# Adaptive block with differential attention, recurrent and spatial-gating branches, layer norm

A Trainium2 kernel in Tile, and a series of changes to it. Each change is traced through the code, then its result is given.

The kernel splits most of its large fp32 operands into high and low parts and runs each slice of an `mm3` product as three TensorE matmuls into two `acc` or three `big` PSUM slots. Weights stream through `w_dma`, `w_conv` and `w_next` in the order of the `want` calls, using three `raw` and four `w` slots. Attention loops over 32 query tiles with `scores`, `softmax`, `combine`, `transp` and `values`, while `todo` units and queued `chores` prepare later heads in between. Head outputs gather in `ob`, are gated by `ob_gate`, and then the recurrent and spatial-gating branches add into `macc` before the output projection and layer norm. `manual_schedule` names the tensor engine; data dependencies and tile slots order the work between engines.

## The kernel

This version passes the check below.

~~~python
from contextlib import ExitStack
import numpy as np
import concourse.bass as bass
import concourse.tile as tile
from concourse import mybir
from concourse.masks import make_identity
from concourse._compat import with_exitstack
F32 = mybir.dt.float32
F32R = mybir.dt.float32r
AF = mybir.ActivationFunctionType
ALU = mybir.AluOpType
PSUM = bass.MemoryType.PSUM
P = 128
D = 1024
KT = 8
T = 512
TC = 256
TA = T + TC
H = 8
CW = 256
ALPHA = 2.0 ** 0.25
EPS = 1e-5
@with_exitstack
def block_kernel(ctx, tc, x, c, cctx_in, c_ctx, w_ada, b_ada, w_in, b_in, conv_w, conv_b,
                 lru_wa, lru_ba, lru_wx, lru_bx, lru_lambda, diff_lambda, diff_norm_g,
                 sgu_ln_g, sgu_ln_b, sgu_w, sgu_b, w_branch, w_out, ln_g, ln_b,
                 rope_c, rope_s, out):
    nc = tc.nc
    V, S, G, PE = nc.vector, nc.scalar, nc.gpsimd, nc.tensor
    def f(ap):
        return ap.bitcast(F32)
    ctx.enter_context(tc.manual_schedule(engines={nc.tensor.engine}))
    cp = ctx.enter_context(tc.tile_pool(name="cp", bufs=1))
    gp = ctx.enter_context(tc.tile_pool(name="gp", bufs=1))
    wp = ctx.enter_context(tc.tile_pool(name="wp", bufs=2))
    acc = ctx.enter_context(tc.tile_pool(name="acc", bufs=2, space=PSUM))
    big = ctx.enter_context(tc.tile_pool(name="big", bufs=3, space=PSUM))
    def acc_t(name):
        return acc.tile([P, 512], F32, tag="acc", name=name)
    def big_t(name):
        return big.tile([P, 1024], F32, tag="big", name=name)
    def split(dst_h, dst_l, src):
        S.copy(dst_h, src)
        V.tensor_tensor(dst_l, src, f(dst_h), ALU.subtract)
    def mm3(ps, A, B, asl, bsl, first=True, last=True):
        n = len(asl)
        for i in range(n):
            ah, al = A[0][asl[i]], A[1][asl[i]]
            bh, bl = B[0][bsl[i]], B[1][bsl[i]]
            PE.matmul(ps, ah, bh, start=(first and i == 0), stop=False)
            PE.matmul(ps, ah, bl, start=False, stop=False)
            PE.matmul(ps, al, bh, start=False, stop=(last and i == n - 1))
    def proj_cm(ps, W, X, n0, n1, ks=range(KT)):
        mm3(ps, W, X, [np.s_[:, k, :] for k in ks], [np.s_[:, k, n0:n1] for k in ks],
            0 in ks, KT - 1 in ks)
    def proj_tm(ps, X, tt, W, ks=range(KT)):
        mm3(ps, X, W, [np.s_[:, k, tt * P:(tt + 1) * P] for k in ks],
            [np.s_[:, k, :] for k in ks], 0 in ks, KT - 1 in ks)
    reqs, pieces, raws, parts = [], [], {}, {}
    state = {"dma": 0, "conv": 0, "use": 0, "alloc": 0, "lo": G}
    def want(kind, src, c0):
        i = len(reqs)
        reqs.append((kind, src, c0, 1 if kind == "cm" else 2))
        pieces.extend([(i, 0)] if kind == "cm" else [(i, 0), (i, 1)])
    def w_dma():
        if state["dma"] >= len(pieces):
            return
        i, part = pieces[state["dma"]]
        kind, src, c0, _ = reqs[i]
        if kind == "cm":
            raw = wp.tile([P, KT, P], F32, tag="raw", bufs=3, name=f"raw{i}")
            nc.sync.dma_start(raw, src[:, c0:c0 + P].rearrange("(k p) c -> p k c", p=P))
        else:
            raw = wp.tile([P, KT // 2, CW], F32, tag="raw", bufs=3, name=f"raw{i}_{part}")
            nc.sync.dma_start(raw, src[part * 512:part * 512 + 512, c0:c0 + CW]
                              .rearrange("(k p) c -> p k c", p=P))
        raws[state["dma"]] = raw
        state["dma"] += 1
    def w_conv():
        j = state["conv"]
        i, part = pieces[j]
        kind = reqs[i][0]
        if kind == "cm":
            t = wp.tile([P, 2, KT, P], F32R, tag="w", bufs=4, name=f"w{i}")
            parts[i] = (t[:, 0], t[:, 1])
            h, l = parts[i]
        else:
            if part == 0:
                parts[i] = tuple(wp.tile([P, KT, CW], F32R, tag="w", bufs=4, name=f"w{i}{n}")
                                 for n in "hl")
            h, l = (t[:, 4 * part:4 * part + 4] for t in parts[i])
        if part == 0:
            state["alloc"] += reqs[i][3]
        S.copy(h, raws[j])
        state["lo"].tensor_tensor(l, raws[j], f(h), ALU.subtract)
        state["conv"] += 1
        w_dma()
    def pump(n=1):
        for _ in range(n):
            if state["conv"] >= len(pieces):
                return
            i, part = pieces[state["conv"]]
            held = sum(r[3] for r in reqs[:max(state["use"] - 1, 0)])
            if part == 0 and state["alloc"] + reqs[i][3] - held > 4:
                return
            w_conv()
    def w_next():
        i = state["use"]
        state["use"] += 1
        while state["conv"] < len(pieces) and pieces[state["conv"]][0] <= i:
            w_conv()
        return parts[i]
    win = w_in[0]
    def want_qk(h):
        want("cm", win, 3 * D + h * P)
        want("cm", win, 2 * D + h * P)
    def want_v(p):
        want("tm", win, 4 * D + p * CW)
    def want_gb(h):
        want("cm", win, 5 * D + h * P)
    plan = [("gb", 0, 0), ("gb", 1, 0), ("qk", 2, 3), ("v", 1, 5.5), ("qk", 3, 7), ("qk", 4, 11),
            ("v", 2, 13.5), ("qk", 5, 15), ("qk", 6, 19), ("v", 3, 21.5), ("qk", 7, 23), ("gb", 2, 0),
            ("gb", 3, 0), ("gb", 4, 0), ("gb", 5, 0), ("gb", 6, 31), ("gb", 7, 32)]
    want_qk(0)
    want_qk(1)
    want_v(0)
    for kind, i, _ in plan:
        {"qk": want_qk, "v": want_v, "gb": want_gb}[kind](i)
    want("cm", win, 0)
    for g in range(8):
        if g < 7:
            want("cm", win, (g + 1) * P)
        want("cm", win, 10 * D + g * P)
        want("cm", w_branch[0, 1], g * P)
    for g in range(8):
        want("cm", win, D + g * P)
    for j in range(4):
        want("tm", win, 7 * D + j * CW)
    for g in range(8):
        want("cm", win, 9 * D + g * P)
        want("cm", w_branch[0, 0], g * P)
    for j in range(4):
        want("tm", win, 6 * D + j * CW)
    for g in range(8):
        want("cm", win, 8 * D + g * P)
    for g in range(8):
        want("cm", win, 11 * D + g * P)
    for g in range(8):
        want("cm", w_branch[0, 2], g * P)
    for j in range(4):
        want("tm", w_out[0], j * CW)
    ident = cp.tile([P, P], F32, name="ident")
    make_identity(nc, ident)
    ones = cp.tile([P, P], F32, name="ones")
    V.memset(ones, 1.0 / P)
    epst = cp.tile([P, 1], F32, name="epst")
    V.memset(epst, EPS)
    tiny = cp.tile([P, 1], F32, name="tiny")
    V.memset(tiny, 2.0 ** -100)
    sc16 = cp.tile([P, 16], F32, name="sc16")
    colA = cp.tile([P, P], F32, name="colA")
    colB = cp.tile([P, P], F32, name="colB")
    colC = cp.tile([P, P], F32, name="colC")
    mods = cp.tile([P, 4, KT], F32, name="mods")
    gcol = cp.tile([P, 1], F32, name="gcol")
    nlam = cp.tile([P, 1], F32, name="nlam")
    lam1 = cp.tile([P, 1], F32, name="lam1")
    vbias = cp.tile([P, 8], F32, name="vbias")
    n8sp = cp.tile([P, 16], F32, name="n8sp")
    p8sp = cp.tile([P, 16], F32, name="p8sp")
    xh = gp.tile([P, 2, KT, T], F32R, tag="x", name="xhl")
    X = (xh[:, 0], xh[:, 1])
    chl = gp.tile([P, 2, KT, TC], F32R, tag="c", name="chl")
    C = (chl[:, 0], chl[:, 1])
    def bcol(t):
        return colC[:, t:t + 1]
    pre = {}
    with tc.tile_pool(name="hd", bufs=1) as hd:
        xtok = hd.tile([P, 4, D], F32, name="xtok")
        ctok = hd.tile([P, 2, D], F32, name="ctok")
        rowA = hd.tile([P, P], F32, name="rowA")
        V.memset(rowA, 0.0)
        nc.sync.dma_start(rowA[0:8, :], c[0].rearrange("(k p) -> k p", p=P))
        nc.sync.dma_start(rowA[8:16, :], c_ctx.rearrange("(k p) -> k p", p=P))
        nc.sync.dma_start(rowA[16:40, :], b_ada[0].rearrange("(k p) -> k p", p=P))
        w32 = hd.tile([P, KT, 32], F32, name="w32")
        V.memset(w32, 0.0)
        rowB = hd.tile([P, P], F32, name="rowB")
        rowC = hd.tile([P, P], F32, name="rowC")
        V.memset(rowB, 0.0)
        V.memset(rowC, 0.0)
        dl = hd.tile([P, 4, 64], F32, name="dl")
        adaw = {}
        def load_ada(r):
            for c0 in (256 * r, 1024 + 256 * r):
                adaw[c0] = hd.tile([P, KT, 256], F32, tag="ada", bufs=6, name=f"ada{c0}")
            n = KT // 2 if r == 0 else KT
            for k0 in range(0, KT, n):
                for c0 in (256 * r, 1024 + 256 * r):
                    nc.sync.dma_start(adaw[c0][:, k0:k0 + n],
                                      w_ada[0][k0 * P:(k0 + n) * P, c0:c0 + 256]
                                      .rearrange("(k p) c -> p k c", p=P))
        def load_x(r):
            cs = slice(256 * r, 256 * r + 256)
            nc.sync.dma_start(xtok[:, :, cs], x[0].rearrange("(t p) d -> p t d", p=P)[:, :, cs])
        def load_c(r):
            cs = slice(256 * r, 256 * r + 256)
            nc.sync.dma_start(ctok[:, :, cs],
                              cctx_in[0].rearrange("(t p) d -> p t d", p=P)[:, :, cs])
        load_x(0)
        load_ada(0)
        w_dma()
        w_dma()
        load_c(0)
        load_x(1)
        load_ada(1)
        w_dma()
        w_conv()
        w_conv()
        load_c(1)
        load_x(2)
        load_ada(2)
        load_c(2)
        load_x(3)
        load_c(3)
        tb = big_t("tcolA")
        PE.transpose(tb[:, 0:P], rowA, ident)
        V.tensor_copy(colA, tb[:, 0:P])
        sg = hd.tile([P, 16], F32, name="sg16")
        S.activation(sg, colA[:, 0:16], AF.Sigmoid)
        V.tensor_tensor(sc16, sg, colA[:, 0:16], ALU.mult)
        V.tensor_copy(w32[:, :, 0], sc16[:, 0:8])
        V.tensor_copy(w32[:, :, 1], sc16[:, 8:16])
        adas = {}
        def ada_mm(r):
            ps = acc_t(f"ada{r}")
            for k in range(KT):
                for j in range(4):
                    c0 = 256 * r + (1024 if j >= 2 else 0)
                    PE.matmul(ps[32 * j:32 * j + 32, 0:P], w32[:, k, :],
                              adaw[c0][:, k, (j % 2) * P:(j % 2) * P + P],
                              start=(k == 0), stop=(k == KT - 1), tile_position=(0, 32 * j))
            sb = hd.tile([P, P], F32, tag="adas", bufs=2, name=f"adas{r}")
            V.tensor_copy(sb, ps[:, 0:P])
            adas[r] = sb
        def ada_cols(r):
            tp = acc_t(f"adat{r}")
            PE.transpose(tp[:, 0:P], adas[r], ident)
            tv = tp[:, 0:P].rearrange("p (t j i) -> p t j i", t=2, j=2)
            for i in range(2):
                for sc in range(2):
                    o = 16 + 8 * sc + 2 * r
                    V.scalar_tensor_tensor(mods[:, 2 * i + sc, 2 * r:2 * r + 2], tv[:, sc, :, i],
                                           float(sc), colA[:, o:o + 2], op0=ALU.add, op1=ALU.add)
        def to_cm(r, i):
            tok, n = ((xtok, T), (ctok, TC))[i]
            tps = [big_t(f"x{i}_0")] if r == 0 else [acc_t(f"x{i}_{r}{j}") for j in range(2 - i)]
            pss = []
            for j in range(2):
                k = 2 * r + j
                ps = tps[j][:, 0:n] if len(tps) == 2 else tps[0][:, j * n:j * n + n]
                for tt in range(n // P):
                    PE.transpose(ps[:, tt * P:(tt + 1) * P], tok[:, tt, k * P:(k + 1) * P], ident)
                pss.append(ps)
            return pss
        def modulate(r, i, pss):
            dst, n = ((xh, T), (chl, TC))[i]
            for j in range(2):
                k = 2 * r + j
                xm = hd.tile([P, n], F32, tag=f"xm{i}", bufs=2, name=f"xm{i}_{k}")
                V.tensor_scalar(xm, pss[j], mods[:, 2 * i + 1, k:k + 1], mods[:, 2 * i, k:k + 1],
                                op0=ALU.mult, op1=ALU.add)
                S.copy(dst[:, 0, k, :], xm)
                (V if i == 0 else G).tensor_tensor(dst[:, 1, k, :], xm, f(dst[:, 0, k, :]),
                                                   ALU.subtract)
        x0 = to_cm(0, 0)
        ada_mm(0)
        ada_cols(0)
        load_ada(3)
        bi = b_in[0].rearrange("(k p) -> k p", p=P)
        nc.sync.dma_start(rowC[0:96, :], bi)
        nc.sync.dma_start(rowB[104:105, :], diff_norm_g)
        nc.sync.dma_start(dl, diff_lambda[0].rearrange("r d -> (r d)").partition_broadcast(P))
        nc.sync.dma_start(rowB[72:88, :], lru_lambda[0].rearrange("d (k p) -> (d k) p", p=P))
        nc.sync.dma_start(rowB[0:32, :], conv_w[0].rearrange("j (k p) -> (j k) p", p=P))
        nc.sync.dma_start(rowB[32:40, :], conv_b[0].rearrange("(k p) -> k p", p=P))
        nc.sync.dma_start(rowB[40:56, :], lru_ba[0].rearrange("d (k p) -> (d k) p", p=P))
        nc.sync.dma_start(rowB[56:72, :], lru_bx[0].rearrange("d (k p) -> (d k) p", p=P))
        nc.sync.dma_start(rowB[88:96, :], sgu_b[0])
        modulate(0, 0, x0)
        modulate(0, 1, to_cm(0, 1))
        state["use"] = 4
        bks = [big_t(f"pre{i}") for i in range(3)]
        for h in range(2):
            pre["k", h], pre["q", h] = bks[h][:, 0:512], bks[h][:, 512:1024]
            pre["kc", h] = bks[2][:, 512 * h:512 * h + TC]
        for r in range(4):
            ks = range(2 * r, 2 * r + 2)
            proj_cm(pre["k", 0], parts[0], X, 0, T, ks)
            proj_cm(pre["q", 0], parts[1], X, 0, T, ks)
            if r == 3:
                proj_cm(pre["kc", 0], parts[0], C, 0, TC, ks)
            else:
                ada_mm(r + 1)
            if r == 0:
                w_conv()
                w_conv()
            proj_cm(pre["k", 1], parts[2], X, 0, T, ks)
            if r < 3:
                ada_cols(r + 1)
                modulate(r + 1, 0, to_cm(r + 1, 0))
            proj_cm(pre["q", 1], parts[3], X, 0, T, ks)
            if r < 3:
                modulate(r + 1, 1, to_cm(r + 1, 1))
            if r < 3:
                proj_cm(pre["kc", 0], parts[0], C, 0, TC, ks)
            proj_cm(pre["kc", 1], parts[2], C, 0, TC, ks)
        w_conv()
        w_conv()
        tb = acc_t("tcolB")
        PE.transpose(tb[:, 0:P], rowC, ident)
        PE.transpose(tb[:, P:2 * P], rowB, ident)
        V.tensor_copy(colC, tb[:, 0:P])
        V.tensor_copy(colB, tb[:, P:2 * P])
        pr = hd.tile([P, 2, 64], F32, name="pr")
        V.tensor_tensor(pr, dl[:, 0:4:2, :], dl[:, 1:4:2, :], ALU.mult)
        l2 = hd.tile([P, 2], F32, name="l2")
        V.tensor_reduce(l2, pr, mybir.AxisListType.X, ALU.add)
        e2 = hd.tile([P, 2], F32, name="e2")
        S.preload_act_table_set("natural_log_exp_and_others")
        S.activation(e2, l2, AF.Exp)
        V.scalar_tensor_tensor(nlam, e2[:, 1:2], -(0.8 - 0.6), e2[:, 0:1], op0=ALU.add,
                               op1=ALU.subtract)
        V.tensor_scalar(lam1, nlam, 1.0, None, op0=ALU.add)
        V.tensor_scalar(vbias, colC[:, 32:40], lam1, None, op0=ALU.mult)
        V.tensor_scalar(gcol, colB[:, 104:105], 1.0 - (0.8 - 0.6), None, op0=ALU.mult)
    sp16 = {n: cp.tile([P, 16], F32, name="sp" + n) for n in ("ab", "mx", "y", "z", "z2", "q")}
    def softplus():
        lam = colB[:, 72:88]
        ab, mx, y, z, z2, q = (sp16[n] for n in ("ab", "mx", "y", "z", "z2", "q"))
        ops = [lambda: V.tensor_scalar(ab, lam, -1.0, None, op0=ALU.mult),
               lambda: V.tensor_scalar(mx, ab, 0.0, None, op0=ALU.max),
               lambda: V.tensor_tensor(ab, ab, lam, ALU.max),
               lambda: S.activation(y, ab, AF.Exp, scale=-1.0),
               lambda: V.tensor_scalar(z, y, 2.0, None, op0=ALU.add),
               lambda: V.reciprocal(z, z),
               lambda: V.tensor_tensor(z, z, y, ALU.mult),
               lambda: V.tensor_tensor(z2, z, z, ALU.mult),
               lambda: V.memset(q, 2.0 / 19)]
        for n in range(17, 0, -2):
            ops.append(lambda: V.tensor_tensor(q, q, z2, ALU.mult))
            ops.append(lambda n=n: V.tensor_scalar(q, q, 2.0 / n, None, op0=ALU.add))
        ops += [lambda: V.tensor_tensor(q, q, z, ALU.mult),
                lambda: V.tensor_tensor(q, q, mx, ALU.add),
                lambda: V.tensor_scalar(p8sp, q, 8.0, None, op0=ALU.mult),
                lambda: V.tensor_scalar(n8sp, q, -8.0, None, op0=ALU.mult)]
        for fn in ops:
            chore(0.08, "softplus", fn)
    ob = gp.tile([P, H, T], F32, tag="h", name="ob")
    shmask = [(i + 16) % 32 for i in range(32)]
    at = tc.alloc_tile_pool(name="at", bufs=1, reuse_waits="tile")
    ropc = at.tile([P, T], F32, name="ropc")
    rops = at.tile([P, T], F32, name="rops")
    nc.sync.dma_start(ropc, rope_c)
    nc.sync.dma_start(rops, rope_s)
    vhl, qds, kds, sbs = {}, {}, {}, {}
    chores = []
    def chore(cost, tag, fn):
        chores.append((cost, tag, fn))
    turn = [None]
    def drain(budget):
        while chores and budget > 0:
            tags = []
            for _, t, _ in chores:
                if t not in tags:
                    tags.append(t)
            tag = tags[1] if len(tags) > 1 and turn[0] == tags[0] else tags[0]
            j = next(j for j, ch in enumerate(chores) if ch[1] == tag)
            cost, turn[0], fn = chores.pop(j)
            budget -= cost
            fn()
    def drain_tag(tag):
        while any(t == tag for _, t, _ in chores):
            drain(0.01)
    zq = []
    def z_evac(ps, b, name):
        if name in ("k1", "q1"):
            z = ob[:, 6 + (name == "q1"), :]
            S.activation(z, ps, AF.Identity, bias=b)
            return z
        if len(zq) >= 2:
            drain_tag(zq.pop(0))
        z = at.tile([P, T], F32, tag="z", bufs=2, name="z" + name)
        S.activation(z, ps, AF.Identity, bias=b)
        zq.append(name)
        return z
    def rope(z, name):
        t = {}
        def c0():
            t[0] = at.tile([P, T], F32, tag="t1", bufs=2, name="t1" + name)
            V.stream_shuffle(t[0], z, shmask)
            G.tensor_tensor(z, z, ropc, ALU.mult)
        chore(0.6, name, c0)
        chore(0.6, name, lambda: V.tensor_tensor(t[0], t[0], rops, ALU.mult))
        chore(0.6, name, lambda: V.tensor_tensor(z, z, t[0], ALU.add))
    def q_evac(h, ps):
        n = f"q{h}"
        z = z_evac(ps, bcol(16 + h), n)
        rope(z, n)
        qd = at.tile([P, 4, T], F32R, tag="qd", bufs=2, name="qd" + n)
        qds[h] = qd
        def hi():
            for m in range(2):
                a = slice(64 * m, 64 * m + 64)
                if h < 2:
                    S.mul(qd[a, 2 * m, :], z[a], 0.125)
                else:
                    V.tensor_scalar(qd[a, 2 * m, :], z[a], 0.125, None, op0=ALU.mult)
        def fin(m):
            a, b = slice(64 * m, 64 * m + 64), slice(64 - 64 * m, 128 - 64 * m)
            V.scalar_tensor_tensor(qd[a, 2 * m + 1, :], z[a], 0.125, f(qd[a, 2 * m, :]),
                                   op0=ALU.mult, op1=ALU.subtract)
            G.dma_start(qd[b, 2 * m:2 * m + 2, :], qd[a, 2 * m:2 * m + 2, :])
        chore(0.7, n, hi)
        chore(0.6, n, lambda: fin(0))
        chore(0.6, n, lambda: fin(1))
    def k_split(n, kd, z, sl):
        def hi():
            for m in range(2):
                a = slice(64 * m, 64 * m + 64)
                if n[1:] in "01":
                    S.copy(kd[a, m, sl], z[a])
                else:
                    V.tensor_copy(kd[a, m, sl], z[a])
        def lo(m):
            a, b = slice(64 * m, 64 * m + 64), slice(64 - 64 * m, 128 - 64 * m)
            V.tensor_tensor(kd[b, m, sl], z[a], f(kd[a, m, sl]), ALU.subtract)
        w = (sl.stop - sl.start) / 960
        chore(w + 0.15, n, hi)
        chore(w + 0.07, n, lambda: lo(0))
        chore(w + 0.07, n, lambda: lo(1))
    def k_evac(h, ps):
        n = f"k{h}"
        z = z_evac(ps, bcol(24 + h), n)
        rope(z, n)
        kds[h] = at.tile([P, 2, TA], F32R, tag="kd", bufs=2, name="kd" + n)
        k_split(n, kds[h], z, slice(0, T))
    def kc_evac(h, ps):
        drain_tag(f"c{h - 1}")
        zc = at.tile([P, TC], F32, tag="zc", bufs=1, name=f"zc{h}")
        S.activation(zc, ps, AF.Identity, bias=bcol(24 + h))
        k_split(f"c{h}", kds[h], zc, slice(T, TA))
    def v_alloc(p):
        for h in (2 * p, 2 * p + 1):
            vhl[h] = (at.tile([P, 6, P], F32R, tag="vh", bufs=3, name=f"vh{h}"),
                      at.tile([P, 6, P], F32R, tag="vl", bufs=3, name=f"vl{h}"))
    def v_evac(p, tt, ps):
        for hh in range(2):
            vh, vl = vhl[2 * p + hh]
            split(vh[:, tt, :], vl[:, tt, :], ps[:, hh * P:(hh + 1) * P])
    def v_group(p, W, tt):
        if p == 0 and 2 <= tt < 5:
            ps = big_t(f"v{p}_{tt}")
        else:
            ps = acc_t(f"v{p}_{tt}")
        if tt < 4:
            proj_tm(ps[:, 0:CW], X, tt, W)
        else:
            proj_tm(ps[:, 0:CW], C, tt - 4, W)
        pump()
        v_evac(p, tt, ps[:, 0:CW])
    def ob_gate(h):
        G.tensor_tensor(ob[:, h, :], ob[:, h, :], sbs[h], ALU.mult)
    done = set()
    def units(kind, i):
        W = {}
        if kind == "qk":
            def u0():
                W[0] = w_next()
                ps = acc_t(f"k{i}")
                proj_cm(ps, W[0], X, 0, T)
                pump()
                k_evac(i, ps)
            def u1():
                ps = acc_t(f"kc{i}")
                proj_cm(ps[:, 0:TC], W[0], C, 0, TC)
                pump()
                kc_evac(i, ps[:, 0:TC])
            def u2():
                ps = acc_t(f"q{i}")
                proj_cm(ps, w_next(), X, 0, T)
                pump()
                q_evac(i, ps)
            return [(5.2, u0), (2.6, u1), (5.2, u2)]
        if kind == "v":
            def mk(tt):
                def u():
                    if tt == 0:
                        vhl["w", i] = w_next()
                        v_alloc(i)
                    v_group(i, vhl["w", i], tt)
                return u
            return [(2.6, mk(tt)) for tt in range(6)]
        def u():
            ps = acc_t(f"gb{i}")
            proj_cm(ps, w_next(), X, 0, T)
            pump()
            sg = at.tile([P, T], F32, tag="sg", bufs=3, name=f"sgb{i}")
            S.activation(sg, ps, AF.Sigmoid, bias=bcol(40 + i))
            V.scalar_tensor_tensor(sg, ps, bcol(40 + i), sg, op0=ALU.add, op1=ALU.mult)
            sbs[i] = sg
            if i in done:
                ob_gate(i)
            S.preload_act_table_set("natural_log_exp_and_others")
        return [(5.2, u)]
    for h in range(2):
        k_evac(h, pre["k", h])
        q_evac(h, pre["q", h])
        kc_evac(h, pre["kc", h])
        if h == 0:
            drain(3)
    state["lo"] = G
    for _, u in units("v", 0):
        u()
        drain(2.0)
    es, sms, wts = {}, {}, {}
    def scores(i):
        h, qt = divmod(i, 4)
        for t in (f"q{h}", f"k{h}", f"c{h}"):
            drain_tag(t)
        qs = slice(qt * P, (qt + 1) * P)
        sps = []
        for m in range(2):
            sp = big_t(f"s{i}_{m}")
            for sl in (slice(0, 512), slice(512, TA)):
                for j in range(2):
                    PE.matmul(sp[:, sl], qds[h][:, 2 * m + j, qs], kds[h][:, m, sl],
                              start=(j == 0), stop=(j == 1))
            sps.append(sp)
        return sps
    def softmax(i, sps):
        sm = at.tile([P, 2], F32, tag="sm", bufs=2, name=f"sm{i}")
        mxn = at.tile([P, 2], F32, tag="mxn", bufs=2, name=f"mxn{i}")
        es[i] = []
        for m in range(2):
            V.tensor_reduce(mxn[:, m:m + 1], sps[m][:, 0:TA], mybir.AxisListType.X, ALU.max,
                            negate=True)
            e = sps[1][:, 0:TA]
            if m == 0:
                e = at.tile([P, TA], F32, tag="e0", bufs=2, name=f"e0_{i}")
            S.activation(e, sps[m][:, 0:TA], AF.Exp, bias=mxn[:, m:m + 1], accum_out=sm[:, m:m + 1])
            es[i].append(e)
        V.reciprocal(sm[:, 0:1], sm[:, 0:1])
        S.mul(es[i][0], es[i][0], sm[:, 0:1])
        sms[i] = sm
    def combine(i):
        sm, (e0, e1) = sms[i], es[i]
        V.reciprocal(sm[:, 1:2], sm[:, 1:2])
        V.tensor_tensor(sm[:, 1:2], sm[:, 1:2], nlam, ALU.mult)
        V.scalar_tensor_tensor(e0, e1, sm[:, 1:2], e0, op0=ALU.mult, op1=ALU.add)
    def transp(i):
        tp = big_t(f"t{i}")
        for kt in range(6):
            PE.transpose(tp[:, kt * P:(kt + 1) * P], es[i][0][:, kt * P:(kt + 1) * P], ident)
        return tp
    def wt_split(i, tp):
        h, qt = divmod(i, 4)
        if qt == 0:
            wts[h] = (at.tile([P, 6, T], F32R, tag="wth", name=f"wth{h}"),
                      at.tile([P, 6, T], F32R, tag="wtl", name=f"wtl{h}"))
        qs = slice(qt * P, (qt + 1) * P)
        split(wts[h][0][:, :, qs], wts[h][1][:, :, qs],
              tp[:, 0:TA].rearrange("p (k q) -> p k q", k=6))
    def values(h):
        ps = acc_t(f"o{h}")
        ix = [np.s_[:, kt, :] for kt in range(6)]
        mm3(ps, vhl[h], wts[h], ix, ix)
        sq = at.tile([P, T], F32, tag="sg", bufs=3, name=f"sq{h}")
        S.activation(sq, ps, AF.Square, bias=vbias[:, h:h + 1])
        V.tensor_scalar(ob[:, h, :], ps, vbias[:, h:h + 1], gcol, op0=ALU.add, op1=ALU.mult)
        return sq
    def rms(h, sq):
        pm = acc_t(f"ms{h}")
        PE.matmul(pm, ones, sq, start=True, stop=True)
        S.activation(sq, pm, AF.Ln, bias=epst)
        S.activation(sq, sq, AF.Exp, scale=-0.5)
        G.tensor_tensor(ob[:, h, :], ob[:, h, :], sq, ALU.mult)
        done.add(h)
        if h in sbs:
            ob_gate(h)
    def after_scores(i, sqs):
        h, qt = divmod(i, 4)
        if qt == 0 and h > 0:
            sqs.append((h - 1, values(h - 1)))
        wt_split(i, transp(i))
    def finish(sqs):
        while sqs:
            rms(*sqs.pop(0))
    sqs = []
    todo = [(t, e, u) for kind, j, e in plan for t, u in units(kind, j)]
    pace, spent = 6.0, 0.0
    todo.pop(0)[2]()
    for i in range(4 * H):
        softmax(i, scores(i))
        drain(1.6)
        combine(i)
        spent = max(spent, pace * (i - 0.5))
        n = 0
        while n == 0 or (todo and spent < pace * (i + 1) - 2.5 and i + 0.5 >= todo[0][1]):
            if todo and i + 0.5 * (n > 0) >= todo[0][1]:
                t, _, u = todo.pop(0)
                spent += t
                u()
            if n == 0:
                if i > 0:
                    after_scores(i - 1, sqs)
                drain(2.5)
            else:
                finish(sqs)
                drain(1.0)
            n += 1
        finish(sqs)
        if i == 20:
            softplus()
        pump()
    drain(99)
    while len(todo) > 1:
        todo.pop(0)[2]()
    after_scores(31, sqs)
    todo.pop(0)[2]()
    sqs.append((7, values(7)))
    ps0 = acc_t("xa0")
    W = w_next()
    proj_cm(ps0, W, X, 0, T)
    pump()
    finish(sqs)
    ps1 = acc_t("xac0")
    proj_cm(ps1[:, 0:TC], W, C, 0, TC)
    at.release()
    g2 = ctx.enter_context(tc.tile_pool(name="g2", bufs=1, reuse_waits="tile"))
    hs = g2.tile([P, 2, KT, T], F32R, tag="hs", name="hsB")
    ha = g2.tile([P, H, T], F32, tag="h2", name="ha")
    HS = (hs[:, 0], hs[:, 1])
    lr = tc.alloc_tile_pool(name="lr", bufs=1, reuse_waits="tile")
    NJ = T + 2 + TC
    lraw, lws, xcs, xhl2, RIA = {}, {}, {}, {}, {}
    def lru_dma(g):
        wl = lr.tile([P, 4, P], F32, tag="lw", bufs=1, name=f"lw{g}")
        for j, w in enumerate((lru_wa, lru_wx)):
            nc.sync.dma_start(wl[:, j:4:2, :], w[0, :, g].rearrange("d p q -> p d q"))
        lraw[g] = wl
    def lru_w(g):
        lwh = lr.tile([P, 4, P], F32R, tag="lwh", bufs=1, name=f"lwh{g}")
        lwl = lr.tile([P, 4, P], F32R, tag="lwl", bufs=1, name=f"lwl{g}")
        S.copy(lwh, lraw[g])
        G.tensor_tensor(lwl, lraw[g], f(lwh), ALU.subtract)
        lws[g] = (lwh, lwl)
        if g < 7:
            lru_dma(g + 1)
    pad = lr.tile([P, 773], F32, name="pad")
    for a, b in ((0, 2), (514, 516), (772, 773)):
        V.memset(pad[:, a:b], 0.0)
    def conv_in(g, ps0, ps1):
        V.tensor_scalar(pad[:, 2:514], ps0, bcol(g), None, op0=ALU.add)
        V.tensor_scalar(pad[:, 516:772], ps1[:, 0:TC], bcol(g), None, op0=ALU.add)
    def conv(g):
        xc = lr.tile([P, NJ], F32, tag="xc", bufs=2, name=f"xc{g}")
        V.tensor_scalar(xc, pad[:, 0:NJ], colB[:, g:g + 1], colB[:, 32 + g:33 + g],
                        op0=ALU.mult, op1=ALU.add)
        for jj in range(1, 4):
            V.scalar_tensor_tensor(xc, pad[:, jj:jj + NJ], colB[:, 8 * jj + g:8 * jj + g + 1], xc,
                                   op0=ALU.mult, op1=ALU.add)
        xcs[g] = xc
    def conv_split(g):
        xch = lr.tile([P, NJ], F32R, tag="xch", bufs=1, name=f"xch{g}")
        xcl = lr.tile([P, NJ], F32R, tag="xcl", bufs=1, name=f"xcl{g}")
        S.copy(xch, xcs[g])
        G.tensor_tensor(xcl, xcs[g], f(xch), ALU.subtract)
        xhl2[g] = (xch, xcl)
    def blockdiag(g):
        RI = []
        for d in range(2):
            for w, bc in ((0, 40), (1, 56)):
                ps = big_t(f"ri{g}{d}{w}")
                for sl in (slice(0, 512), slice(512, NJ)):
                    mm3(ps[:, sl], lws[g], xhl2[g], [np.s_[:, 2 * d + w, :]], [np.s_[:, sl]])
                t = lr.tile([P, NJ], F32, tag=f"ri{w}", bufs=2, name=f"rt{g}{d}{w}")
                S.activation(t, ps[:, 0:NJ], AF.Sigmoid,
                             bias=colB[:, bc + 8 * d + g:bc + 8 * d + g + 1])
                RI.append(t)
        R, I = [RI[0], RI[2]], [RI[1], RI[3]]
        A = []
        for d in range(2):
            G.tensor_tensor(I[d], I[d], xcs[g], ALU.mult)
        for d in range(2):
            a = lr.tile([P, NJ], F32, tag="a", bufs=2, name=f"a{g}{d}")
            S.activation(a, R[d], AF.Exp, scale=n8sp[:, 8 * d + g:8 * d + g + 1])
            A.append(a)
            S.activation(R[d], R[d], AF.Tanh, scale=p8sp[:, 8 * d + g:8 * d + g + 1])
        for d in range(2):
            a2 = lr.tile([P, NJ], F32, tag="a2", bufs=1, name=f"a2{g}{d}")
            S.activation(a2, A[d], AF.Square)
            V.scalar_tensor_tensor(R[d], a2, 1.0, R[d], op0=ALU.add, op1=ALU.mult)
        RIA[g] = (R, I, A)
    def lru_sqrt(g):
        for r in RIA[g][0]:
            S.activation(r, r, AF.Sqrt, bias=tiny)
    def lru_scan(g):
        R, I, A = RIA[g]
        for d in range(2):
            a, bt, h = A[d], I[d], R[d]
            V.tensor_tensor(bt, bt, h, ALU.mult)
            if d == 0:
                V.tensor_tensor_scan(h[:, 514:770], a[:, 514:770], bt[:, 514:770], 0.0,
                                     ALU.mult, ALU.add)
                V.tensor_tensor_scan(ha[:, g, :], a[:, 0:512], bt[:, 0:512],
                                     h[:, 769:770], ALU.mult, ALU.add)
            else:
                V.tensor_tensor_scan(h[:, 514:770][:, ::-1], a[:, 514:770][:, ::-1],
                                     bt[:, 514:770][:, ::-1], 0.0, ALU.mult, ALU.add)
                V.tensor_tensor_scan(h[:, 0:512][:, ::-1], a[:, 0:512][:, ::-1],
                                     bt[:, 0:512][:, ::-1], h[:, 514:515], ALU.mult, ALU.add)
                V.tensor_tensor(ha[:, g, :], ha[:, g, :], h[:, 0:512], ALU.add)
    lru_dma(0)
    conv_in(0, ps0, ps1)
    conv(0)
    lru_w(0)
    conv_split(0)
    macc = None
    for g in range(8):
        if g < 7:
            W = w_next()
            ps0 = acc_t(f"xa{g + 1}")
            proj_cm(ps0, W, X, 0, T)
            pump()
            ps1 = acc_t(f"xac{g + 1}")
            proj_cm(ps1[:, 0:TC], W, C, 0, TC)
            pump()
            conv_in(g + 1, ps0, ps1)
        if g > 0:
            lru_scan(g - 1)
        if g < 7:
            conv(g + 1)
        if g == 0:
            for h in range(8):
                split(hs[:, 0, h, :], hs[:, 1, h, :], ob[:, h, :])
            macc = gp.tile([P, KT, T], F32, tag="h", name="macc")
        ps = acc_t(f"gt1{g}")
        proj_cm(ps, w_next(), X, 0, T)
        pump()
        sgm = lr.tile([P, T], F32, tag="sgm", bufs=1, name=f"sgm1{g}")
        S.activation(sgm, ps, AF.Sigmoid, bias=bcol(80 + g))
        blockdiag(g)
        if g < 7:
            lru_w(g + 1)
            conv_split(g + 1)
        ps = acc_t(f"y1{g}")
        proj_cm(ps, w_next(), HS, 0, T)
        pump()
        V.tensor_tensor(macc[:, g, :], ps, sgm, ALU.mult)
        lru_sqrt(g)
    ps0 = acc_t("ga0")
    proj_cm(ps0, w_next(), X, 0, T)
    pump()
    lru_scan(7)
    lr.release()
    state["lo"] = V
    sp = tc.alloc_tile_pool(name="sp", bufs=1, reuse_waits="tile")
    def silu_gate(col0, hsrc, hset, name, ps=None, before=None):
        for g in range(8):
            if ps is None:
                ps = acc_t(f"{name}{g}")
                proj_cm(ps, w_next(), X, 0, T)
                pump()
            if before is not None:
                before(g)
            sg = sp.tile([P, T], F32, tag="sg", bufs=2, name=f"sg{name}{g}")
            b = bcol(col0 * 8 + g)
            S.activation(sg, ps, AF.Sigmoid, bias=b)
            V.scalar_tensor_tensor(sg, ps, b, sg, op0=ALU.add, op1=ALU.mult)
            V.tensor_tensor(sg, sg, hsrc(g), ALU.mult)
            split(hset[:, 0, g, :], hset[:, 1, g, :], sg)
            ps = None
    hsA = g2.tile([P, 2, KT, T], F32R, tag="hs", name="hsA")
    silu_gate(1, lambda g: ha[:, g, :], hsA, "ga", ps=ps0)
    def bcast(src, name):
        t = sp.tile([P, D], F32, tag="bc", bufs=2, name=name)
        nc.sync.dma_start(t, src.partition_broadcast(P))
        return t
    def proj_tokens(dst, bias, name):
        for j in range(4):
            W = w_next()
            for tt in range(4):
                ps = acc_t(f"{name}{j}_{tt}")
                proj_tm(ps[:, 0:CW], X, tt, W)
                pump()
                V.tensor_tensor(dst[:, tt, j * CW:(j + 1) * CW], ps[:, 0:CW],
                                bias[:, j * CW:(j + 1) * CW], ALU.add)
    vz = sp.tile([P, 4, D], F32, name="vz")
    proj_tokens(vz, bcast(b_in[0, 7 * D:8 * D], "bvv"), "sv")
    lg = bcast(sgu_ln_g[0], "lg")
    lb = bcast(sgu_ln_b[0], "lb")
    mv = sp.tile([P, 4, 2], F32, name="mv")
    rs = sp.tile([P, 4], F32, name="rs")
    def ln_stats():
        for tt in range(4):
            st = sp.tile([P, 2, 6], F32, tag="st", bufs=2, name=f"st{tt}")
            for i in range(2):
                V.bn_stats(st[:, i, :], vz[:, tt, i * 512:(i + 1) * 512])
            V.bn_aggr(mv[:, tt, :], st)
        S.activation(rs, mv[:, :, 1], AF.Sqrt, bias=epst)
        V.reciprocal(rs, rs)
    def ln_apply(tt):
        V.tensor_scalar(vz[:, tt, :], vz[:, tt, :], mv[:, tt, 0:1], rs[:, tt:tt + 1],
                        op0=ALU.subtract, op1=ALU.mult)
        V.tensor_tensor(vz[:, tt, :], vz[:, tt, :], lg, ALU.mult)
        V.tensor_tensor(vz[:, tt, :], vz[:, tt, :], lb, ALU.add)
    wss = []
    wsall = sp.tile([P, 8, P], F32, name="wsall")
    nc.sync.dma_start(wsall, sgu_w[0].rearrange("g p q -> p g q"))
    def sgu_w_prep(g):
        ws = wsall[:, g, :]
        tp = big_t(f"wst{g}")
        PE.transpose(tp[:, 0:P], ws, ident)
        wsh = sp.tile([P, P], F32R, tag=f"wsh{g}", name=f"wsh{g}")
        wsl = sp.tile([P, P], F32R, tag=f"wsl{g}", name=f"wsl{g}")
        split(wsh, wsl, tp[:, 0:P])
        wss.append((wsh, wsl))
    ln_stats()
    for g in range(8):
        ps = acc_t(f"gt0{g}")
        proj_cm(ps, w_next(), X, 0, T)
        pump()
        sgm = sp.tile([P, T], F32, tag="sg", bufs=2, name=f"sgm0{g}")
        S.activation(sgm, ps, AF.Sigmoid, bias=bcol(72 + g))
        ps = acc_t(f"y0{g}")
        proj_cm(ps, w_next(), (hsA[:, 0], hsA[:, 1]), 0, T)
        pump()
        V.tensor_tensor(sgm, ps, sgm, ALU.mult)
        V.tensor_tensor(macc[:, g, :], macc[:, g, :], sgm, ALU.add)
        if g % 2 == 0:
            ln_apply(g // 2)
        sgu_w_prep(g)
    u = gp.tile([P, 4, D], F32, tag="c", name="u")
    proj_tokens(u, bcast(b_in[0, 6 * D:7 * D], "bu"), "u")
    def sgu_mm(g):
        vnh = sp.tile([P, 4, P], F32R, tag="vnh", bufs=1, name=f"vnh{g}")
        vnl = sp.tile([P, 4, P], F32R, tag="vnl", bufs=1, name=f"vnl{g}")
        gs = slice(g * P, (g + 1) * P)
        split(vnh, vnl, vz[:, :, gs])
        ps = big_t(f"sgu{g}")[:, 0:T].rearrange("p (n c) -> p n c", n=4)
        mm3(ps, wss[g], (vnh, vnl), [np.s_[:, :]], [np.s_[:, :, :]])
        V.scalar_tensor_tensor(u[:, :, gs], ps, colB[:, 88 + g:89 + g], u[:, :, gs], op0=ALU.add,
                               op1=ALU.mult)
    sut = {}
    def su_before(g):
        if g < 7:
            sgu_mm(g + 1)
        tp = big_t(f"su{g}")
        for tt in range(4):
            PE.transpose(tp[:, tt * P:(tt + 1) * P], u[:, tt, g * P:(g + 1) * P], ident)
        sut[g] = tp[:, 0:T]
    sgu_mm(0)
    hsC = g2.tile([P, 2, KT, T], F32R, tag="hs", name="hsC")
    silu_gate(8, lambda g: sut[g], hsC, "gc", before=su_before)
    sgc = g2.tile([P, KT, T], F32, tag="h2", name="sgc")
    for g in range(8):
        ps = acc_t(f"gt2{g}")
        proj_cm(ps, w_next(), X, 0, T)
        pump()
        S.activation(sgc[:, g, :], ps, AF.Sigmoid, bias=bcol(88 + g))
    sp.release()
    op = ctx.enter_context(tc.tile_pool(name="op", bufs=1, reuse_waits="tile"))
    lg = op.tile([P, D], F32, name="lgo")
    nc.sync.dma_start(lg, ln_g[0].partition_broadcast(P))
    lb = op.tile([P, D], F32, name="lbo")
    nc.sync.dma_start(lb, ln_b[0].partition_broadcast(P))
    gt = op.tile([P, D], F32, name="gt")
    nc.sync.dma_start(gt, b_ada[0, 2 * D:3 * D].partition_broadcast(P))
    adg = {}
    w32 = op.tile([P, KT, 32], F32, name="w32o")
    V.memset(w32, 0.0)
    V.tensor_copy(w32[:, :, 0], sc16[:, 0:8])
    def gate_load(r):
        for j in range(4):
            c0 = 2 * D + j * 256 + r * P
            t = op.tile([P, KT, P], F32, tag=f"adg{j}", name=f"adg{r}{j}")
            nc.sync.dma_start(t, w_ada[0][:, c0:c0 + P].rearrange("(k p) c -> p k c", p=P))
            adg[j] = t
    def gate_row(r):
        ps = big_t(f"gr{r}")
        for k in range(KT):
            for j in range(4):
                PE.matmul(ps[32 * j:32 * j + 32, 0:P], w32[:, k, :], adg[j][:, k, :],
                          start=(k == 0), stop=(k == KT - 1), tile_position=(0, 32 * j))
        sb = op.tile([P, P], F32, tag="grs", bufs=2, name=f"grs{r}")
        V.tensor_copy(sb, ps[:, 0:P])
        gb = op.tile([P, 4, P], F32, tag="grb", bufs=1, name=f"grb{r}")
        for j in range(4):
            G.partition_broadcast(gb[:, j, :], sb[32 * j:32 * j + 1, :])
        gv = gt.rearrange("p (j r c) -> p j r c", j=4, r=2)[:, :, r, :]
        V.tensor_tensor(gv, gv, gb, ALU.add)
    gate_load(0)
    xr = gp.tile([P, 4, D], F32, tag="c", name="xr")
    mhl = gp.tile([P, 2, KT, T], F32R, tag="x", name="mhl")
    for g in range(8):
        ps = acc_t(f"y2{g}")
        proj_cm(ps, w_next(), (hsC[:, 0], hsC[:, 1]), 0, T)
        pump()
        V.tensor_tensor(sgc[:, g, :], ps, sgc[:, g, :], ALU.mult)
        V.tensor_tensor(macc[:, g, :], macc[:, g, :], sgc[:, g, :], ALU.add)
        split(mhl[:, 0, g, :], mhl[:, 1, g, :], macc[:, g, :])
        if g == 1:
            nc.sync.dma_start(xr, x[0].rearrange("(t p) d -> p t d", p=P))
        if g == 2:
            gate_row(0)
            gate_load(1)
        if g == 5:
            gate_row(1)
    M = (mhl[:, 0], mhl[:, 1])
    sto = op.tile([P, 4, 3, 6], F32, name="sto")
    def outp(tt, j, W):
        ps = acc_t(f"out{tt}_{j}")
        proj_tm(ps[:, 0:CW], M, tt, W)
        pump()
        cs = slice(j * CW, (j + 1) * CW)
        tm = op.tile([P, CW], F32, tag="tm", bufs=2, name=f"tm{tt}_{j}")
        V.tensor_tensor(tm, ps[:, 0:CW], gt[:, cs], ALU.mult)
        V.scalar_tensor_tensor(xr[:, tt, cs], xr[:, tt, cs], ALPHA, tm, op0=ALU.mult, op1=ALU.add)
    for j in range(2):
        W = w_next()
        for tt in range(4):
            outp(tt, j, W)
            if j == 1:
                V.bn_stats(sto[:, tt, 0, :], xr[:, tt, 0:512])
    W2 = w_next()
    W3 = w_next()
    cut = 768
    for tt in range(4):
        outp(tt, 2, W2)
        outp(tt, 3, W3)
        V.bn_stats(sto[:, tt, 1, :], xr[:, tt, 512:1024])
        mv = op.tile([P, 2], F32, tag="mvo", bufs=2, name=f"mvo{tt}")
        V.bn_aggr(mv, sto[:, tt, 0:2, :])
        rs = op.tile([P, 1], F32, tag="rso", bufs=2, name=f"rso{tt}")
        S.activation(rs, mv[:, 1:2], AF.Sqrt, bias=epst)
        V.reciprocal(rs, rs)
        nm = op.tile([P, 1], F32, tag="nmo", bufs=2, name=f"nmo{tt}")
        V.scalar_tensor_tensor(nm, mv[:, 0:1], -1.0, rs, op0=ALU.mult, op1=ALU.mult)
        a, b = xr[:, tt, 0:cut], xr[:, tt, cut:D]
        S.activation(b, b, AF.Identity, bias=nm, scale=rs)
        G.tensor_tensor(b, b, lg[:, cut:D], ALU.mult)
        G.tensor_tensor(b, b, lb[:, cut:D], ALU.add)
        V.scalar_tensor_tensor(a, a, mv[:, 0:1], lg[:, 0:cut], op0=ALU.subtract, op1=ALU.mult)
        V.scalar_tensor_tensor(a, a, rs, lb[:, 0:cut], op0=ALU.mult, op1=ALU.add)
        nc.sync.dma_start(out[0, tt * P:(tt + 1) * P, :], xr[:, tt, :])
_INS = ["x", "c", "ctx", "c_ctx", "w_ada", "b_ada", "w_in", "b_in", "conv_w", "conv_b",
        "lru_wa", "lru_ba", "lru_wx", "lru_bx", "lru_lambda", "diff_lambda", "diff_norm_g",
        "sgu_ln_g", "sgu_ln_b", "sgu_w", "sgu_b", "w_branch", "w_out", "ln_g", "ln_b"]
_OUTS = [((1, T, D), "float32")]
def _rope_tables():
    grid_w, nf = 64, 16
    t = np.arange(T)
    freqs = np.float32(10000.0) ** (-np.arange(nf, dtype=np.float32) / np.float32(nf))
    row = (t // grid_w).astype(np.float32)
    col = (t % grid_w).astype(np.float32)
    cs = np.empty((P, T), np.float32)
    sn = np.empty((P, T), np.float32)
    for p in range(P):
        a, half, k = (p // 32) % 2, (p // 16) % 2, p % 16
        ang = (row if a == 0 else col) * freqs[k]
        cs[p] = np.cos(ang)
        sn[p] = np.sin(ang) if half else -np.sin(ang)
    return cs, sn
def kernel(**inputs):
    import concourse.bacc as _bacc
    import concourse.tile as _tile
    from concourse import mybir as _mybir
    from concourse.bass_utils import run_bass_kernel_spmd as _run
    nc = _bacc.Bacc("TRN2", target_bir_lowering=False, num_devices=1)
    arrays, args = {}, []
    given = {name: np.ascontiguousarray(inputs[name]) for name in _INS}
    given["rope_c"], given["rope_s"] = _rope_tables()
    for name, a in given.items():
        arrays[f"in_{name}_dram"] = a
        args.append(nc.dram_tensor(f"in_{name}_dram", a.shape, _mybir.dt.from_np(a.dtype),
                                   kind="ExternalInput").ap())
    for i, (shape, dtype) in enumerate(_OUTS):
        dt = _mybir.dt.from_np(np.dtype(dtype))
        args.append(nc.dram_tensor(f"out_{i}_dram", shape, dt, kind="ExternalOutput").ap())
    with _tile.TileContext(nc) as tc:
        block_kernel(tc, *args)
    r = _run(nc, [arrays], core_ids=[0])
    return r.results[0]["out_0_dram"]
~~~

## The check

Each version is built for the chip and then run in the instruction-level simulator with its race detector on. The run must end, and the outputs must be finite and agree with the reference within bounds. A version can fail by a data race (a PSUM bank conflict among them), a semaphore race, a deadlock, NaN or inf, wrong values, a read of memory that it has not written, or a refusal by the build. The simulator fills memory that was never written with NaN and refuses most reads of bytes that still belong to an earlier tile. Tile gives a tile its slot at its first write; tiles of one tag take their slots in the order in which the code first writes them, while other ready work may be reordered; a deadlock over slots is found when the kernel is built.

## Change 1, to the kernel above

~~~diff
--- before.py
+++ after.py
@@ -118,9 +118,9 @@
         want("tm", win, 4 * D + p * CW)
     def want_gb(h):
         want("cm", win, 5 * D + h * P)
-    plan = [("gb", 0, 0), ("gb", 1, 0), ("qk", 2, 3), ("v", 1, 5.5), ("qk", 3, 7), ("qk", 4, 11),
-            ("v", 2, 13.5), ("qk", 5, 15), ("qk", 6, 19), ("v", 3, 21.5), ("qk", 7, 23), ("gb", 2, 0),
-            ("gb", 3, 0), ("gb", 4, 0), ("gb", 5, 0), ("gb", 6, 31), ("gb", 7, 32)]
+    plan = [("gb", 0, 0), ("gb", 1, 0), ("gb", 2, 0), ("gb", 3, 0), ("qk", 2, 3), ("v", 1, 5.5),
+            ("qk", 3, 7), ("qk", 4, 11), ("v", 2, 13.5), ("qk", 5, 15), ("qk", 6, 19),
+            ("v", 3, 21.5), ("qk", 7, 23), ("gb", 4, 0), ("gb", 5, 0), ("gb", 6, 31), ("gb", 7, 32)]
     want_qk(0)
     want_qk(1)
     want_v(0)
@@ -174,6 +174,7 @@
     C = (chl[:, 0], chl[:, 1])
     def bcol(t):
         return colC[:, t:t + 1]
+    sgb = gp.tile([P, KT, T], F32, tag="h", name="sgb")
     pre = {}
     with tc.tile_pool(name="hd", bufs=1) as hd:
         xtok = hd.tile([P, 4, D], F32, name="xtok")
@@ -505,7 +506,7 @@
             ps = acc_t(f"gb{i}")
             proj_cm(ps, w_next(), X, 0, T)
             pump()
-            sg = at.tile([P, T], F32, tag="sg", bufs=3, name=f"sgb{i}")
+            sg = sgb[:, i, :]
             S.activation(sg, ps, AF.Sigmoid, bias=bcol(40 + i))
             V.scalar_tensor_tensor(sg, ps, bcol(40 + i), sg, op0=ALU.add, op1=ALU.mult)
             sbs[i] = sg
@@ -575,7 +576,7 @@
         ps = acc_t(f"o{h}")
         ix = [np.s_[:, kt, :] for kt in range(6)]
         mm3(ps, vhl[h], wts[h], ix, ix)
-        sq = at.tile([P, T], F32, tag="sg", bufs=3, name=f"sq{h}")
+        sq = at.tile([P, T], F32, tag="sq", bufs=3, name=f"sq{h}")
         S.activation(sq, ps, AF.Square, bias=vbias[:, h:h + 1])
         V.tensor_scalar(ob[:, h, :], ps, vbias[:, h:h + 1], gcol, op0=ALU.add, op1=ALU.mult)
         return sq
~~~

The change moves the gates of heads 2 and 3 earlier in `plan`, stores all gate results in one `gp` tile `sgb` under tag `h`, and gives `sq` its own three-slot tag. Two things are to be checked: whether tag `h` provides the slots that `sgb`, `ob` and `macc` need over their lifetimes, and whether every `qk` unit still runs before the `scores` call that reads its `qds` and `kds`.

Pool `gp` is opened with `bufs=1`, so tag `h` has one slot for `sgb`, `ob` and `macc`. A slot is given at the first write, so calling `gp.tile` early reserves nothing for `sgb`. The first write under the tag comes from `k_evac(1, ...)`: `z_evac` sets `z = ob[:, 6 + (name == "q1"), :]` and fills it, ahead of the `todo.pop(0)[2]()` that runs gate 0. `ob` stays live through `split(hs[:, 0, h, :], hs[:, 1, h, :], ob[:, h, :])`.

Gate 0's Sigmoid writes `sgb[:, 0, :]` and so waits for `ob` to leave. `ob` leaves after that `split`, the `split` follows `ob_gate(0)`, and `ob_gate(0)` reads `sbs[0]`, which is `sgb[:, 0, :]`. One slot faces two live tiles, and the circle is closed. The blocked Sigmoids also keep `gb0` and `gb1` in both `acc` slots, so `gb2` gets none.

By `pace`, the last `qk` units of heads 2 to 7 run at `i` = 4, 9, 12, 16, 20 and 24, ahead of `scores` 8, 12, 16, 20, 24 and 28. That place holds, but the build deadlocks.

Verdict: it deadlocks.

Result: the version deadlocked.

~~~text
DeadlockException: Deadlock detected!
Tile sgb_96 (needed by I-938, InstActivation from kernel.py::510) is waiting for a slot of tag 'h' of pool 'gp' (bufs=1); all of that tag's slots are held by ob_650.
Tile w11h_1173 (needed by I-1175, InstTensorCopy from kernel.py::94) is waiting for a slot of tag 'w' of pool 'wp' (bufs=4); all of that tag's slots are held by w10_1048, w7_933, w8_988, w9_996.
Tile gb2_1023 (needed by I-1024, InstMatmult from kernel.py::50) is waiting for a slot of tag 'acc' of pool 'acc' (bufs=2); all of that tag's slots are held by gb0_908, gb1_963.
Tile raw13_1177 (needed by I-1178, InstDMACopy from kernel.py::72) is waiting for a slot of tag 'raw' of pool 'wp' (bufs=3); all of that tag's slots are held by raw11_0_991, raw11_1_999, raw12_1051.
[cut]
~~~

## Change 2, to the kernel above

~~~diff
--- before.py
+++ after.py
@@ -118,9 +118,9 @@
         want("tm", win, 4 * D + p * CW)
     def want_gb(h):
         want("cm", win, 5 * D + h * P)
-    plan = [("gb", 0, 0), ("gb", 1, 0), ("qk", 2, 3), ("v", 1, 5.5), ("qk", 3, 7), ("qk", 4, 11),
-            ("v", 2, 13.5), ("qk", 5, 15), ("qk", 6, 19), ("v", 3, 21.5), ("qk", 7, 23), ("gb", 2, 0),
-            ("gb", 3, 0), ("gb", 4, 0), ("gb", 5, 0), ("gb", 6, 31), ("gb", 7, 32)]
+    plan = [("gb", 0, 0), ("gb", 1, 0), ("gb", 2, 0), ("gb", 3, 0), ("qk", 2, 3), ("v", 1, 5.5),
+            ("qk", 3, 7), ("qk", 4, 11), ("v", 2, 13.5), ("qk", 5, 15), ("qk", 6, 19),
+            ("v", 3, 21.5), ("qk", 7, 23), ("gb", 4, 0), ("gb", 5, 0), ("gb", 6, 31), ("gb", 7, 32)]
     want_qk(0)
     want_qk(1)
     want_v(0)
@@ -472,6 +472,7 @@
     def ob_gate(h):
         G.tensor_tensor(ob[:, h, :], ob[:, h, :], sbs[h], ALU.mult)
     done = set()
+    sgb = gp.tile([P, KT, T], F32, tag="h", name="sgb")
     def units(kind, i):
         W = {}
         if kind == "qk":
@@ -505,7 +506,7 @@
             ps = acc_t(f"gb{i}")
             proj_cm(ps, w_next(), X, 0, T)
             pump()
-            sg = at.tile([P, T], F32, tag="sg", bufs=3, name=f"sgb{i}")
+            sg = sgb[:, i, :]
             S.activation(sg, ps, AF.Sigmoid, bias=bcol(40 + i))
             V.scalar_tensor_tensor(sg, ps, bcol(40 + i), sg, op0=ALU.add, op1=ALU.mult)
             sbs[i] = sg
@@ -575,7 +576,7 @@
         ps = acc_t(f"o{h}")
         ix = [np.s_[:, kt, :] for kt in range(6)]
         mm3(ps, vhl[h], wts[h], ix, ix)
-        sq = at.tile([P, T], F32, tag="sg", bufs=3, name=f"sq{h}")
+        sq = at.tile([P, T], F32, tag="sq", bufs=2, name=f"sq{h}")
         S.activation(sq, ps, AF.Square, bias=vbias[:, h:h + 1])
         V.tensor_scalar(ob[:, h, :], ps, vbias[:, h:h + 1], gcol, op0=ALU.add, op1=ALU.mult)
         return sq
~~~

The change moves two gate units earlier in `plan`, writes gate results into slices of a `gp` tile `sgb` requested after `ob` under tag `h`, and gives `sq` a two-slot tag. Two things are to be checked: whether `sgb` can obtain a slot of tag `h` at its first write while `ob` keeps the one it needs, and whether `w_next` returns each reordered unit its own weights.

`ob` and `sgb` are both tiles of `gp`, 16 KB per partition, under `tag="h"`, and `gp` has `bufs=1`. The evacuation of `k1` into `ob[:, 6 + (name == "q1"), :]` is the first write under the tag, so `ob` owns the only slot when gate 0 starts. Its last readers are the eight `split` calls on `ob[:, h, :]` at `g == 0`, far beyond the attention loop.

The Sigmoid into `sg = sgb[:, i, :]` for gate 0 needs that slot. The slot is freed by the `split` calls; for head 0 the `split` reads what `ob_gate(0)` wrote; `ob_gate(0)` multiplies by `sbs[0]`, the slice that the Sigmoid has yet to write. Each step waits for the next and the last waits for the first. `gb0` and `gb1` remain in the two `acc` slots, so the third gate's `gb2` cannot begin.

`plan` feeds both the `want` calls and `todo`. Unit `v` 0 takes request 4, gates 0 to 3 take 5 to 8, `k2` takes 9, `q2` 10 and `v` 1 takes 11, so `w_next` matches each unit. The slot circle still deadlocks the build.

Verdict: it deadlocks.

Result: the version deadlocked.

~~~text
DeadlockException: Deadlock detected!
Tile sgb_657 (needed by I-938, InstActivation from kernel.py::510) is waiting for a slot of tag 'h' of pool 'gp' (bufs=1); all of that tag's slots are held by ob_649.
Tile w11h_1173 (needed by I-1175, InstTensorCopy from kernel.py::94) is waiting for a slot of tag 'w' of pool 'wp' (bufs=4); all of that tag's slots are held by w10_1048, w7_933, w8_988, w9_996.
Tile gb2_1023 (needed by I-1024, InstMatmult from kernel.py::50) is waiting for a slot of tag 'acc' of pool 'acc' (bufs=2); all of that tag's slots are held by gb0_908, gb1_963.
Tile raw13_1177 (needed by I-1178, InstDMACopy from kernel.py::72) is waiting for a slot of tag 'raw' of pool 'wp' (bufs=3); all of that tag's slots are held by raw11_0_991, raw11_1_999, raw12_1051.
[cut]
~~~

## Change 3, to the kernel above

~~~diff
--- before.py
+++ after.py
@@ -174,6 +174,7 @@
     C = (chl[:, 0], chl[:, 1])
     def bcol(t):
         return colC[:, t:t + 1]
+    sgb = gp.tile([P, KT, T], F32, tag="h", name="sgb")
     pre = {}
     with tc.tile_pool(name="hd", bufs=1) as hd:
         xtok = hd.tile([P, 4, D], F32, name="xtok")
@@ -505,7 +506,7 @@
             ps = acc_t(f"gb{i}")
             proj_cm(ps, w_next(), X, 0, T)
             pump()
-            sg = at.tile([P, T], F32, tag="sg", bufs=3, name=f"sgb{i}")
+            sg = sgb[:, i, :]
             S.activation(sg, ps, AF.Sigmoid, bias=bcol(40 + i))
             V.scalar_tensor_tensor(sg, ps, bcol(40 + i), sg, op0=ALU.add, op1=ALU.mult)
             sbs[i] = sg
@@ -575,7 +576,7 @@
         ps = acc_t(f"o{h}")
         ix = [np.s_[:, kt, :] for kt in range(6)]
         mm3(ps, vhl[h], wts[h], ix, ix)
-        sq = at.tile([P, T], F32, tag="sg", bufs=3, name=f"sq{h}")
+        sq = at.tile([P, T], F32, tag="sq", bufs=2, name=f"sq{h}")
         S.activation(sq, ps, AF.Square, bias=vbias[:, h:h + 1])
         V.tensor_scalar(ob[:, h, :], ps, vbias[:, h:h + 1], gcol, op0=ALU.add, op1=ALU.mult)
         return sq
~~~

The change keeps `plan`, replaces the rotating gate tiles with slices of a `gp` tile `sgb` requested before `ob` under tag `h`, and gives `sq` a two-slot tag. Two things are to be checked: whether the slots of tag `h` let `sgb` and `ob` both hold their data until `ob_gate` has read them, and whether each `sq` is last read in `rms` before its slot is rewritten.

Tag `h` belongs to `gp`, whose `bufs=1` gives it a single slot. `sgb` is requested first but written second: `k_evac(1, ...)` and `q_evac(1, ...)` put their projections into `ob[:, 6 + (name == "q1"), :]` before any gate unit runs. `ob` therefore takes the slot and holds it until `split(hs[:, 0, h, :], hs[:, 1, h, :], ob[:, h, :])` has read all eight heads.

Gate 0's Sigmoid into `sgb[:, 0, :]` must wait for those reads. The read of head 0 comes after `ob_gate(0)` in `rms`, and `ob_gate(0)` reads `sbs[0]`, the very slice that is waiting. Two tiles must be live together in one slot. The stuck Sigmoids of gates 0 and 1 also hold both `acc` slots, and the next unit of the unchanged `plan`, `k2`, finds no third.

`sq` of head `h` is written in `values(h)` and last read by the `G.tensor_tensor` of `rms(h)`, both at `i` = 4h + 5 for heads 0 to 6. With two slots it is reused eight iterations later, and head 7 follows the loop. That place holds; the build deadlocks on tag `h`.

Verdict: it deadlocks.

Result: the version deadlocked.

~~~text
DeadlockException: Deadlock detected!
Tile sgb_96 (needed by I-938, InstActivation from kernel.py::510) is waiting for a slot of tag 'h' of pool 'gp' (bufs=1); all of that tag's slots are held by ob_650.
Tile w10_1216 (needed by I-1217, InstTensorCopy from kernel.py::94) is waiting for a slot of tag 'w' of pool 'wp' (bufs=4); all of that tag's slots are held by w7_933, w8_988, w9h_1107, w9l_1108.
Tile raw13_1219 (needed by I-1220, InstDMACopy from kernel.py::72) is waiting for a slot of tag 'raw' of pool 'wp' (bufs=3); all of that tag's slots are held by raw10_991, raw11_1111, raw12_1160.
Tile k2_1082 (needed by I-1083, InstMatmult from kernel.py::50) is waiting for a slot of tag 'acc' of pool 'acc' (bufs=2); all of that tag's slots are held by gb0_908, gb1_963.
[cut]
~~~

## Change 4, to the kernel above

~~~diff
--- before.py
+++ after.py
@@ -158,10 +158,8 @@
     tiny = cp.tile([P, 1], F32, name="tiny")
     V.memset(tiny, 2.0 ** -100)
     sc16 = cp.tile([P, 16], F32, name="sc16")
-    colA = cp.tile([P, P], F32, name="colA")
     colB = cp.tile([P, P], F32, name="colB")
     colC = cp.tile([P, P], F32, name="colC")
-    mods = cp.tile([P, 4, KT], F32, name="mods")
     gcol = cp.tile([P, 1], F32, name="gcol")
     nlam = cp.tile([P, 1], F32, name="nlam")
     lam1 = cp.tile([P, 1], F32, name="lam1")
@@ -176,6 +174,8 @@
         return colC[:, t:t + 1]
     pre = {}
     with tc.tile_pool(name="hd", bufs=1) as hd:
+        colA = hd.tile([P, P], F32, name="colA")
+        mods = hd.tile([P, 4, KT], F32, name="mods")
         xtok = hd.tile([P, 4, D], F32, name="xtok")
         ctok = hd.tile([P, 2, D], F32, name="ctok")
         rowA = hd.tile([P, P], F32, name="rowA")
@@ -334,10 +334,11 @@
         V.tensor_scalar(lam1, nlam, 1.0, None, op0=ALU.add)
         V.tensor_scalar(vbias, colC[:, 32:40], lam1, None, op0=ALU.mult)
         V.tensor_scalar(gcol, colB[:, 104:105], 1.0 - (0.8 - 0.6), None, op0=ALU.mult)
-    sp16 = {n: cp.tile([P, 16], F32, name="sp" + n) for n in ("ab", "mx", "y", "z", "z2", "q")}
+    sp16 = {n: cp.tile([P, 16], F32, name="sp" + n) for n in ("ab", "mx", "y", "z2")}
     def softplus():
         lam = colB[:, 72:88]
-        ab, mx, y, z, z2, q = (sp16[n] for n in ("ab", "mx", "y", "z", "z2", "q"))
+        ab, mx, y, z2 = (sp16[n] for n in ("ab", "mx", "y", "z2"))
+        z, q = p8sp, n8sp
         ops = [lambda: V.tensor_scalar(ab, lam, -1.0, None, op0=ALU.mult),
                lambda: V.tensor_scalar(mx, ab, 0.0, None, op0=ALU.max),
                lambda: V.tensor_tensor(ab, ab, lam, ALU.max),
@@ -365,22 +366,26 @@
     nc.sync.dma_start(rops, rope_s)
     vhl, qds, kds, sbs = {}, {}, {}, {}
     chores = []
-    def chore(cost, tag, fn):
-        chores.append((cost, tag, fn))
-    turn = [None]
+    def chore(cost, tag, fn, after=-1):
+        chores.append((cost, tag, fn, after))
+    turn = [None, -1]
     def drain(budget):
         while chores and budget > 0:
-            tags = []
-            for _, t, _ in chores:
-                if t not in tags:
+            tags, held = [], []
+            for _, t, _, after in chores:
+                if after > turn[1]:
+                    held.append(t)
+                elif t not in tags and t not in held:
                     tags.append(t)
+            if not tags:
+                return
             tag = tags[1] if len(tags) > 1 and turn[0] == tags[0] else tags[0]
             j = next(j for j, ch in enumerate(chores) if ch[1] == tag)
-            cost, turn[0], fn = chores.pop(j)
+            cost, turn[0], fn, _ = chores.pop(j)
             budget -= cost
             fn()
     def drain_tag(tag):
-        while any(t == tag for _, t, _ in chores):
+        while any(ch[1] == tag for ch in chores):
             drain(0.01)
     zq = []
     def z_evac(ps, b, name):
@@ -402,14 +407,15 @@
             G.tensor_tensor(z, z, ropc, ALU.mult)
         chore(0.6, name, c0)
         chore(0.6, name, lambda: V.tensor_tensor(t[0], t[0], rops, ALU.mult))
-        chore(0.6, name, lambda: V.tensor_tensor(z, z, t[0], ALU.add))
+        chore(0.6, name, lambda: V.tensor_tensor(z, z, t[0], ALU.add),
+              -1 if turn[1] < 0 else turn[1] + 1)
     def q_evac(h, ps):
         n = f"q{h}"
         z = z_evac(ps, bcol(16 + h), n)
         rope(z, n)
-        qd = at.tile([P, 4, T], F32R, tag="qd", bufs=2, name="qd" + n)
-        qds[h] = qd
         def hi():
+            qds[h] = at.tile([P, 4, T], F32R, tag="qd", bufs=2, name="qd" + n)
+            qd = qds[h]
             for m in range(2):
                 a = slice(64 * m, 64 * m + 64)
                 if h < 2:
@@ -417,15 +423,19 @@
                 else:
                     V.tensor_scalar(qd[a, 2 * m, :], z[a], 0.125, None, op0=ALU.mult)
         def fin(m):
+            qd = qds[h]
             a, b = slice(64 * m, 64 * m + 64), slice(64 - 64 * m, 128 - 64 * m)
             V.scalar_tensor_tensor(qd[a, 2 * m + 1, :], z[a], 0.125, f(qd[a, 2 * m, :]),
                                    op0=ALU.mult, op1=ALU.subtract)
             G.dma_start(qd[b, 2 * m:2 * m + 2, :], qd[a, 2 * m:2 * m + 2, :])
-        chore(0.7, n, hi)
+        chore(0.7, n, hi, 4 * h - 5)
         chore(0.6, n, lambda: fin(0))
         chore(0.6, n, lambda: fin(1))
-    def k_split(n, kd, z, sl):
+    def k_split(n, h, z, sl):
         def hi():
+            if h not in kds:
+                kds[h] = at.tile([P, 2, TA], F32R, tag="kd", bufs=2, name=f"kd{h}")
+            kd = kds[h]
             for m in range(2):
                 a = slice(64 * m, 64 * m + 64)
                 if n[1:] in "01":
@@ -433,23 +443,23 @@
                 else:
                     V.tensor_copy(kd[a, m, sl], z[a])
         def lo(m):
+            kd = kds[h]
             a, b = slice(64 * m, 64 * m + 64), slice(64 - 64 * m, 128 - 64 * m)
             V.tensor_tensor(kd[b, m, sl], z[a], f(kd[a, m, sl]), ALU.subtract)
         w = (sl.stop - sl.start) / 960
-        chore(w + 0.15, n, hi)
+        chore(w + 0.15, n, hi, 4 * h - 5)
         chore(w + 0.07, n, lambda: lo(0))
         chore(w + 0.07, n, lambda: lo(1))
     def k_evac(h, ps):
         n = f"k{h}"
         z = z_evac(ps, bcol(24 + h), n)
         rope(z, n)
-        kds[h] = at.tile([P, 2, TA], F32R, tag="kd", bufs=2, name="kd" + n)
-        k_split(n, kds[h], z, slice(0, T))
+        k_split(n, h, z, slice(0, T))
     def kc_evac(h, ps):
         drain_tag(f"c{h - 1}")
         zc = at.tile([P, TC], F32, tag="zc", bufs=1, name=f"zc{h}")
         S.activation(zc, ps, AF.Identity, bias=bcol(24 + h))
-        k_split(f"c{h}", kds[h], zc, slice(T, TA))
+        k_split(f"c{h}", h, zc, slice(T, TA))
     def v_alloc(p):
         for h in (2 * p, 2 * p + 1):
             vhl[h] = (at.tile([P, 6, P], F32R, tag="vh", bufs=3, name=f"vh{h}"),
@@ -575,7 +585,7 @@
         ps = acc_t(f"o{h}")
         ix = [np.s_[:, kt, :] for kt in range(6)]
         mm3(ps, vhl[h], wts[h], ix, ix)
-        sq = at.tile([P, T], F32, tag="sg", bufs=3, name=f"sq{h}")
+        sq = at.tile([P, T], F32, tag="sq", bufs=1, name=f"sq{h}")
         S.activation(sq, ps, AF.Square, bias=vbias[:, h:h + 1])
         V.tensor_scalar(ob[:, h, :], ps, vbias[:, h:h + 1], gcol, op0=ALU.add, op1=ALU.mult)
         return sq
@@ -601,7 +611,9 @@
     pace, spent = 6.0, 0.0
     todo.pop(0)[2]()
     for i in range(4 * H):
-        softmax(i, scores(i))
+        sps = scores(i)
+        turn[1] = i
+        softmax(i, sps)
         drain(1.6)
         combine(i)
         spent = max(spent, pace * (i - 0.5))
~~~

The change holds `qd`, `kd` and final rope chores back by score index, moves `colA` and `mods` into `hd`, reuses `p8sp` and `n8sp` as softplus scratch, and gives `sq` one slot. Two things are to be checked: whether each `drain_tag` call finds its tag's chores, including rope's last add, released by `turn[1]`, and whether `softplus` reads `z` and `q` before their aliases are overwritten.

Each `hi` carries `4 * h - 5`. Rope's last add carries -1 before the loop and `turn[1] + 1` inside it, so heads 0 and 1 are free at `turn[1]` = -1. With `plan` and `pace` unchanged, `k` units of heads 2 to 7 run at `i` = 4h - 5 and `q` units at 4h - 4, giving adds 4h - 4 and 4h - 3. `scores(4h)` drains at `turn[1]` = 4h - 1, above all three. In `z_evac`, `k` of head `h` > 2 drains the previous `k`, whose values 4h - 9 and 4h - 8 are below 4h - 5; the drained `q` is already empty. `kc_evac(h)` runs at 4h - 5 or later and needs 4h - 9. Every wait finds released chores and ends.

In `softplus`, `z` is `p8sp` and `q` is `n8sp`. The last read of `z` is `V.tensor_tensor(q, q, z, ALU.mult)`; after adding `mx`, `p8sp` is written from `q`. Only then does the final op scale `q` by -8.0 in place, element onto itself. `blockdiag` reads both results after `drain(99)`, so both places hold. The slots hold too: for head `h` >= 2, `qd` and `kd` are first written at `turn[1]` >= 4h - 5, after the last `scores` call of head h - 2, whose slot they take. `sq` of head `h` is last read in `rms(h)`, which is called before `values(h + 1)`. `colA` and `mods` are last used inside the `hd` block.

Verdict: it passes the check.

Result: the version passed the check.
